# A change to a kernel

A Trainium2 kernel in Tile for eight cores. Each change is traced through the code before it is run; then its result is given, and at the end why.

## The inputs

From the reference program:

~~~python
D_MODEL = 1024
BATCH = 1
SEQ = 2048
DEPTH = 2
N_MIXERS = 3
BLOCK = 128
NORM_EPS = 1e-6
SB_HEADS = 16
SB_HEAD_DIM = 64
SB_WIDTH = SB_HEADS * SB_HEAD_DIM
MLA_HEADS = 8
MLA_NOPE_DIM = 128
MLA_ROPE_DIM = 64
MLA_QK_DIM = MLA_NOPE_DIM + MLA_ROPE_DIM
MLA_V_DIM = 128
MLA_Q_RANK = 256
MLA_KV_RANK = 128
MLA_WIDTH = MLA_HEADS * MLA_V_DIM
ROPE_THETA = 10000.0
SWA_HEADS = 16
SWA_KV_HEADS = 4
SWA_GROUP = SWA_HEADS // SWA_KV_HEADS
SWA_HEAD_DIM = 64
SWA_WINDOW = 128
SWA_WIDTH = SWA_HEADS * SWA_HEAD_DIM
kernel_name = 'hybrid_sb_mla_swa_gated_trunk'
_drawn_inputs = setup_float32
def setup_float32(seed: int = 0) -> dict:
    key = jax.random.key(0)
    ks = jax.random.split(key, 24)
    sb_in = 4 * SB_WIDTH
    mla_in = MLA_Q_RANK + MLA_KV_RANK + MLA_ROPE_DIM + MLA_WIDTH
    swa_in = SWA_WIDTH + 2 * SWA_KV_HEADS * SWA_HEAD_DIM + SWA_WIDTH
    return {
        'x': jax.random.normal(ks[0], (BATCH, SEQ, D_MODEL), jnp.float32),
        'l0_norm': _gain(ks[1], D_MODEL),
        'l0_w_in': _dense(ks[2], D_MODEL, sb_in),
        'l0_w_out': _dense(ks[3], SB_WIDTH, D_MODEL),
        'l1_norm': _gain(ks[4], D_MODEL),
        'l1_w_in': _dense(ks[5], D_MODEL, mla_in),
        'l1_q_a_norm': _gain(ks[6], MLA_Q_RANK),
        'l1_w_uq': _dense(ks[7], MLA_Q_RANK, MLA_HEADS * MLA_QK_DIM),
        'l1_kv_a_norm': _gain(ks[8], MLA_KV_RANK),
        'l1_w_ukv': _dense(ks[9], MLA_KV_RANK, MLA_HEADS * (MLA_NOPE_DIM + MLA_V_DIM)),
        'l1_q_head_norm': _gain(ks[10], MLA_QK_DIM),
        'l1_k_head_norm': _gain(ks[11], MLA_QK_DIM),
        'l1_w_out': _dense(ks[12], MLA_WIDTH, D_MODEL),
        'l2_norm': _gain(ks[13], D_MODEL),
        'l2_w_in': _dense(ks[14], D_MODEL, swa_in),
        'l2_q_head_norm': _gain(ks[15], SWA_HEAD_DIM),
        'l2_k_head_norm': _gain(ks[16], SWA_HEAD_DIM),
        'l2_sinks': 0.5 * jax.random.normal(ks[17], (SWA_HEADS,), jnp.float32),
        'l2_w_out': _dense(ks[18], SWA_WIDTH, D_MODEL),
        'l3_norm': _gain(ks[19], D_MODEL),
        'l3_w_in': _dense(ks[20], D_MODEL, sb_in),
        'l3_w_out': _dense(ks[21], SB_WIDTH, D_MODEL),
    }
def setup_float32(seed=0):
    import zlib
    import numpy as np
    out = dict(_drawn_inputs(seed))
    spreads = {}
    factors = {'l0_norm': 4.636,
     'l1_norm': 8.0,
     'l1_q_a_norm': 8.0,
     'l1_kv_a_norm': 8.0,
     'l1_q_head_norm': 8.0,
     'l1_k_head_norm': 8.0}
    for name, (base, spread) in spreads.items():
        noise = np.random.default_rng([zlib.crc32(name.encode()), seed]).standard_normal(out[name].shape)
        drawn = base * np.exp(spread * noise) if base else spread * noise
        out[name] = __import__('jax').numpy.asarray(drawn.astype(out[name].dtype))
    for name, factor in factors.items():
        out[name] = (out[name] * factor).astype(out[name].dtype)
    return out
def setup_inputs():
    return {k: jnp.asarray(v).astype(jnp.bfloat16) for k, v in setup_float32(0).items()}
~~~

## The kernel

This version passes the check below.

~~~python
import math
import numpy as np
import ml_dtypes
import concourse.bass as bass
from concourse import mybir
AF = mybir.ActivationFunctionType
OP = mybir.AluOpType
AX = mybir.AxisListType
BF = mybir.dt.bfloat16
F16 = mybir.dt.float16
F32 = mybir.dt.float32
I32 = mybir.dt.int32
GROUPS = [list(range(8))]
S = 2048
D = 1024
EPS = 1e-6
CORES = ("core_a", "core_b", "hbm")
def input_shard_spec():
    return {
        "l1_w_uq": (None, CORES),
        "l1_w_ukv": (None, CORES),
    }
class _Off:
    def __init__(self, t, lo):
        self.t, self.lo = t, lo
    def __getitem__(self, idx):
        a, b, c = idx
        return self.t[a, b, c.start - self.lo:c.stop - self.lo]
def _consts():
    ident = np.eye(128, dtype=np.float32)
    i = np.arange(128)
    tri = np.where(i[:, None] > i[None, :], -1.0, 0.0).astype(np.float32)
    neg8 = np.full((128, 128), -1.0, np.float32)
    ones = np.ones((128, 128), np.float32)
    sel = np.zeros((128, 128), np.float32)
    sel[:64] = 1.0
    fold = np.tile(np.eye(64, dtype=np.float32), (2, 2))
    c = np.concatenate([ident, tri, neg8, ones, sel, fold], axis=1)
    half = 32
    inv = (10000.0 ** (-np.arange(half, dtype=np.float32) / half)).astype(np.float32)
    ang = inv[:, None] * np.arange(S, dtype=np.float32)[None, :]
    cos, sin = np.cos(ang), np.sin(ang)
    cs = np.concatenate([cos, cos, -sin, sin], axis=0).astype(np.float32)
    causal = np.where(i[None, :] <= i[:, None], 0.0, -1.0e9).astype(np.float32)
    dif = np.eye(128, dtype=np.float32) - np.eye(128, k=-1, dtype=np.float32)
    nxt = np.zeros((128, 128), np.float32)
    nxt[0, 127] = -1.0
    upper = np.triu(np.ones((128, 128), np.float32), 1)
    return np.concatenate([c, causal, dif, nxt, upper], axis=1).astype(ml_dtypes.bfloat16), cs
class _Fill:
    def __init__(self):
        self.gens = []
    def add(self, *gens):
        self.gens.extend(gens)
    def step(self, n=1):
        while n and self.gens:
            try:
                next(self.gens[0])
                n -= 1
            except StopIteration:
                self.gens.pop(0)
    def drain(self):
        self.step(10 ** 9)
def take(g, n):
    for _ in range(n):
        next(g, None)
        yield
def _space(n):
    for _ in range(n):
        yield
def kernel(tc, ins, outs):
    nc = tc.nc
    x = ins["x"]
    out = outs[0]
    c_np, cs_np = _consts()
    c_dram = nc.inline_tensor(c_np)
    cs_dram = nc.inline_tensor(cs_np)
    csh_dram = nc.inline_tensor(cs_np.astype(np.float16))
    pid = nc.sync.partition_id()
    with tc.sbuf_pool(name="cst", bufs=1) as cst, \
         tc.sbuf_pool(name="wp", bufs=1) as wp, \
         tc.sbuf_pool(name="act", bufs=1) as act, \
         tc.sbuf_pool(name="wk", bufs=2) as wk, \
         tc.sbuf_pool(name="lp", bufs=13) as lp, \
         tc.psum_pool(name="pz", bufs=2) as pz, \
         tc.psum_pool(name="pm", bufs=2) as pm, \
         tc.psum_pool(name="po", bufs=2) as po, \
         tc.manual_schedule():
        warm = cst.tile([128, 2], F32, name="warm")
        nc.vector.memset(warm[:], 0.0)
        nc.scalar.activation(warm[:, 0:1], warm[:, 1:2], AF.Softplus)
        xn = []
        for a in range(2):
            t = act.tile([128, D], BF, name=f"xn{a}")
            for b in range(2):
                nc.sync.dma_start(out=t[b * 64:(b + 1) * 64, :], in_=x[0, bass.ds(pid * 64 + (2 * a + b) * 512, 64), :])
            xn.append(t)
        g0 = cst.tile([128, 8], BF, name="g0")
        nc.sync.dma_start(g0[:], ins["l0_norm"][:].rearrange("(k p) -> p k", p=128))
        cb = cst.tile([128, 10 * 128], BF, name="cb")
        nc.sync.dma_start(cb[:], c_dram[:, :])
        ident, tri, ones, sel, fold = (cb[:, 0:128], cb[:, 128:256], cb[:, 384:512], cb[:, 512:640], cb[:, 640:768])
        causal = cb[:, 768:896]
        dif = cb[:, 896:1024]
        nxt = cb[:, 1024:1152]
        upper = cb[:, 1152:1280]
        w0 = wp.tile([128, 8, 512], BF, name="w0", tag="w0")
        def load_w0(js):
            for j in js:
                nc.sync.dma_start(
                    out=w0[:, :, j * 128:(j + 1) * 128],
                    in_=ins["l0_w_in"][:, bass.ds(pid * 128 + j * 1024, 128)].rearrange("(k p) f -> p k f", p=128))
        load_w0((0,))
        identf = cst.tile([128, 128], F32, name="identf")
        rmask = cst.tile([128, 8, 16], F32, name="rmask")
        nc.gpsimd.memset(rmask[:], 1.0)
        nc.gpsimd.memset(rmask[:, :, 0:1], 0.0)
        c64 = cst.tile([128, 1], F16, name="c64")
        nc.vector.memset(c64[:], 0.5)
        onesf = cst.tile([128, 128], F32, name="onesf")
        nc.gpsimd.memset(onesf[:], 1.0)
        def rstd(dst, ssq, dim, shape, extra=1.0):
            xs = wk.tile(shape, F32, name=f"nx{len(cnt)}", tag=f"nx{shape[1]}", bufs=1)
            t = wk.tile(shape, F32, name=f"nt{len(cnt)}", tag=f"nt{shape[1]}", bufs=1)
            cnt.append(0)
            g = 1.0 / 0.375 ** 2
            nc.vector.tensor_scalar(xs[:], ssq, g / dim, g * EPS, OP.mult, OP.add)
            nc.vector.tensor_scalar(dst.bitcast(I32), xs[:].bitcast(I32), -0.5, 1597463007.0, OP.mult, OP.add)
            nc.vector.tensor_tensor(t[:], dst, dst, OP.mult)
            nc.vector.tensor_tensor(t[:], t[:], xs[:], OP.mult)
            nc.vector.scalar_tensor_tensor(t[:], t[:], -10.0 / 3.0, t[:], OP.add, OP.mult)
            nc.vector.scalar_tensor_tensor(dst, t[:], 5.0, dst, OP.add, OP.mult)
        cnt = []
        xh = [lp.tile([128, 8, 128], F16, name=f"xh{a}", tag="L") for a in range(2)]
        x01 = wp.tile([128, 2, 8, 8, 64], F16, name="x01", tag="x01")
        x23 = wp.tile([128, 2, 8, 8, 64], F16, name="x23", tag="x23")
        xc = [x01[:, 0], x01[:, 1], x23[:, 0], x23[:, 1]]
        def gather_x(c):
            with tc.collective(replica_groups=GROUPS, shared_outs=[xc[c]], sems=1) as cc:
                (r,) = cc.sems
                inc = cc.remote_dma_broadcast_einops(xc[c], xh[c // 2][:, :, (c % 2) * 64:(c % 2) * 64 + 64], remote_sem=r, repeat="R p k t -> S p R k t")
                cc.wait_inc(r, inc, acquire=[xc[c]])
        s0 = wk.tile([128, 2], F32, name="s0", tag="s0", bufs=1)
        r0 = wk.tile([128, 2], F32, name="r0", tag="r0", bufs=1)
        for a in range(2):
            junk = lp.tile([128, D], BF, name=f"junk{a}", tag="L")
            nc.scalar.activation(junk[:], xn[a][:], AF.Square, accum_out=s0[:, a:a + 1])
        for a in range(2):
            rstd(r0[:, a:a + 1], s0[:, a:a + 1], D, [128, 1])
            dh = wk.tile([128, 128], F16, name=f"dh{a}", tag="dg", bufs=6)
            dl = wk.tile([128, 128], F16, name=f"dl{a}", tag="dg", bufs=6)
            nc.vector.tensor_scalar(dh[:], ident, r0[:, a:a + 1], None, OP.mult)
            nc.vector.scalar_tensor_tensor(dl[:], ident, r0[:, a:a + 1], dh[:], OP.mult, OP.subtract)
            t = xn[a]
            for q in range(2):
                pp = pm.tile([128, 4, 128], F32, name=f"xt{a}{q}", tag="mm")
                for k in range(4):
                    kk = q * 4 + k
                    nc.tensor.matmul(pp[:, k, :], t[:, kk * 128:(kk + 1) * 128], dh[:], start=True, stop=False)
                    nc.tensor.matmul(pp[:, k, :], t[:, kk * 128:(kk + 1) * 128], dl[:], start=False, stop=True)
                qs = slice(q * 4, q * 4 + 4)
                nc.vector.tensor_tensor(xh[a][:, qs, :], pp[:], g0[:, qs].unsqueeze(2).to_broadcast([128, 4, 128]), OP.mult)
            gather_x(2 * a)
            if a == 0:
                nc.gpsimd.tensor_copy(w0[0:1, 0, 128:512:128], xh[0][0:1, 7, 0:3])
                load_w0((1, 3, 2))
            gather_x(2 * a + 1)
        qT = act.tile([128, S], F16, name="qT")
        kT = act.tile([128, S], F16, name="kT")
        sg = act.tile([128, S], F16, name="sg")
        v = act.tile([128, 16, 128], F16, name="v")
        dv = act.tile([128, 20, 128], F16, name="dv")
        v0n = act.tile([128, 128], F16, name="v0n")
        v0b = act.tile([128, 128], F32, name="v0b")
        og = act.tile([128, S], F16, name="og")
        nc.vector.memset(v0n[:], 0.0)
        mode = ["B", 0]
        def ps_tile(shape, name):
            if mode[0] == "A":
                mode[1] += 1
                if mode[1] % 3 == 0:
                    return po.tile(shape, F32, name=name, tag="o")
            return pm.tile(shape, F32, name=name, tag="mm")
        def proj0(c):
            cs = slice(c * 512, (c + 1) * 512)
            xT = xc[c]
            for n, (j, dst) in enumerate(((0, qT), (1, kT), (3, sg))):
                pp = ps_tile([128, 512], f"pj{c}{j}")
                for k in range(8):
                    nc.tensor.matmul(pp[:], w0[:, k, j * 128:(j + 1) * 128], xT[:, :, k, :], start=(k == 0), stop=(k == 7))
                    if k == 3:
                        yield
                nc.vector.tensor_copy(dst[:, cs], pp[:])
                yield
            pv = ps_tile([128, 4, 128], f"pv{c}")
            for t in range(4):
                for k in range(8):
                    for e in range(2):
                        nc.tensor.matmul(pv[e * 64:(e + 1) * 64, t, :], xT[:, t * 2 + e, k, :], w0[:, k, 256:384],
                                         start=(k == 0), stop=(k == 7), skip_group_check=True)
                if t == 1:
                    yield
            nc.vector.tensor_copy(v[:, c * 4:c * 4 + 4, :], pv[:])
            yield
            if c == 0:
                nc.vector.tensor_scalar(v0n[0:1, :], v[0:1, 0, :], -1.0, None, OP.mult)
                pb = pm.tile([128, 128], F32, name="pb", tag="mm")
                nc.tensor.matmul(pb[:], ones, v0n[:], start=True, stop=True)
                nc.vector.tensor_copy(v0b[:], pb[:])
            lo = 4 * c - 1 if c else 0
            for part in range(2 if c else 1):
                if part:
                    pd = pm.tile([128, 128], F32, name=f"pd{c}1", tag="mm")
                    blocks = [4 * c - 1]
                else:
                    pd = pm.tile([128, 4, 128], F32, name=f"pd{c}0", tag="mm")
                    blocks = range(4 * c, 4 * c + 4)
                for b in blocks:
                    dst = pd[:] if part else pd[:, b - 4 * c, :]
                    end = b == 4 * c + 3
                    nc.tensor.matmul(dst, dif, v[:, b, :], start=True, stop=end)
                    if not end:
                        nc.tensor.matmul(dst, nxt, v[:, b + 1, :], start=False, stop=True)
                if part:
                    nc.vector.tensor_copy(dv[:, c * 5 - 1, :], pd[:])
                else:
                    nc.vector.tensor_copy(dv[:, c * 5:c * 5 + 4, :], pd[:])
            yield
        L = {}
        W = {}
        A = {}
        TH = {}
        SL = {}
        OA = {}
        def phase_a(c):
            R = 4 * c + 4
            C = po.tile([128, 4, 2, 16], F32, name=f"C{c}", tag="o")
            nc.vector.memset(C[:], 0.0)
            def colsum(j):
                lt = L[c, j]
                for tb in range(max(0, j - 4 * c), 4):
                    for h in range(2):
                        nc.tensor.matmul(C[:, tb, h, R - 1 - j:R - j], lt[:, h, tb * 128:(tb + 1) * 128], ones[:, 0:1], start=True, stop=True)
            for j in range(4 * c + 3, -1, -1):
                lo = max(0, j - 4 * c) * 128
                ts = slice(c * 512 + lo, (c + 1) * 512)
                z = pz.tile([128, 2, 512], F32, name=f"za{c}_{j}", tag="z")
                for h in range(2):
                    hp = slice(h * 64, h * 64 + 64)
                    nc.tensor.matmul(z[:, h, lo:512], kT[hp, j * 128:(j + 1) * 128], qT[hp, ts], start=True, stop=True)
                if lo and c == 0:
                    lt = lp.tile([128, 2, 512], F16, name=f"L{c}_{j}", tag="L")
                elif lo:
                    lt = _Off(lp.tile([128, 2, 512 - lo], F16, name=f"L{c}_{j}", tag=f"L{lo}", bufs=1), lo)
                else:
                    lt = lp.tile([128, 2, 512], F16, name=f"L{c}_{j}", tag="L")
                nc.scalar.activation(lt[:, :, lo:512], z[:, :, lo:512], AF.Softplus, scale=0.125)
                if j >= 4 * c:
                    blk = lt[:, :, lo:lo + 128]
                    nc.gpsimd.affine_select(out=blk, in_=blk, pattern=[[0, 2], [1, 128]], compare_op=OP.is_gt, fill=0.0,
                                            base=0, channel_multiplier=-1)
                L[c, j] = lt
                if j + 2 <= 4 * c + 3:
                    colsum(j + 2)
                yield
            colsum(1)
            colsum(0)
            cum = wk.tile([128, 128], F32, name=f"cum{c}", tag="cum", bufs=2)
            nc.vector.tensor_tensor_scan(cum[:], rmask[:].rearrange("p a r -> p (a r)"), C[:].rearrange("p t h r -> p (t h r)"), 0.0,
                                         OP.mult, OP.add)
            W[c] = cum
            yield
        def phase_b(c):
            R = 4 * c + 4
            w = wk.tile([128, 4, 2, 17], F32, name=f"w{c}", tag="w", bufs=2)
            acc = wk.tile([128, 4, 2, 64], F32, name=f"acc{c}", tag="acc", bufs=2)
            ah = wk.tile([128, 4, 128], F16, name=f"ah{c}", tag="ah", bufs=2)
            A[c] = ah
            pend = []
            def setup():
                wv = w[:].rearrange("p t h r -> p (t h) r")
                nc.gpsimd.memset(wv[:, :, 0:1], 1.0)
                nc.scalar.activation(wv[:, :, 1:R + 1], W[c][:].rearrange("p (a r) -> p a r", a=8)[:, :, 0:R], AF.Exp, scale=-1.0)
                nc.vector.tensor_tensor(acc[:], v0b[:].rearrange("p (h d) -> p h d", h=2).unsqueeze(1).to_broadcast([128, 4, 2, 64]),
                                        w[:, :, :, R:R + 1].to_broadcast([128, 4, 2, 64]), OP.mult)
                nc.gpsimd.tensor_tensor(acc[:], acc[:], v[:, 4 * c:4 * c + 4, :].rearrange("p t (h d) -> p t h d", h=2), OP.add)
            def av(j, at):
                i = j - 4 * c
                lo = max(0, i)
                o = po.tile([128, 4, 2, 64], F32, name=f"o{c}_{j}", tag="o")
                jc, ji = j // 4, j % 4
                slot = jc * 5 + (3 if i == 3 else 4 if ji == 3 else ji)
                for tb in range(lo, 4):
                    for h in range(2):
                        nc.tensor.matmul(o[:, tb, h, :], at[:, h, tb * 128:(tb + 1) * 128], dv[:, slot, h * 64:(h + 1) * 64],
                                         start=True, stop=True)
                tmp = wk.tile([128, 4, 2, 64], F32, name=f"tm{c}_{j}", tag="tmp", bufs=3)
                nc.vector.tensor_tensor(tmp[:, lo:4], o[:, lo:4], w[:, lo:4, :, R - 1 - j:R - j].to_broadcast([128, 4 - lo, 2, 64]),
                                        OP.mult)
                dst = acc[:, lo:4] if j else ah[:].rearrange("p t (h d) -> p t h d", h=2)
                (nc.vector if j % 4 == 1 and c >= 2 else nc.gpsimd).tensor_tensor(dst, acc[:, lo:4], tmp[:, lo:4], OP.add)
            for j in range(4 * c + 3, -1, -1):
                i = j - 4 * c
                lo = max(0, i) * 128
                z = pz.tile([128, 2, 512], F32, name=f"zb{c}_{j}", tag="z")
                lt = L.pop((c, j))
                for h in range(2):
                    nc.tensor.matmul(z[:, h, lo:512], tri, lt[:, h, lo:512], start=True, stop=True)
                at = wk.tile([128, 2, 512], F16, name=f"at{c}_{j}", tag="at", bufs=3)
                nc.scalar.activation(at[:, :, lo:512], z[:, :, lo:512], AF.Exp)
                if i >= 0:
                    blk = at[:, :, lo:lo + 128]
                    nc.vector.tensor_tensor(blk, blk, upper.unsqueeze(1).to_broadcast([128, 2, 128]), OP.mult)
                if j == 4 * c + 2:
                    setup()
                pend.append((j, at))
                if len(pend) > 2:
                    av(*pend.pop(0))
                yield
            av(*pend.pop(0))
            th = wk.tile([128, 512], F16, name=f"th{c}", tag="th")
            nc.scalar.activation(th[:], sg[:, c * 512:(c + 1) * 512], AF.Tanh, scale=0.5)
            TH[c] = th
            yield
            av(*pend.pop(0))
        def finish_b(c):
            cs = slice(c * 512, (c + 1) * 512)
            sl = wk.tile([128, 512], F16, name=f"sl{c}", tag="sl")
            SL[c] = sl
            nc.vector.scalar_tensor_tensor(sl[:], TH[c][:], 1.0, sg[:, cs], OP.add, OP.mult)
            yield
        def finish_c(c):
            cs = slice(c * 512, (c + 1) * 512)
            sl = SL[c]
            ah = A[c]
            ot = pm.tile([128, 4, 128], F32, name=f"ot{c}", tag="mm")
            for t in range(4):
                nc.tensor.matmul(ot[:, t, :], ah[:, t, :], ident, start=True, stop=True)
            nc.vector.scalar_tensor_tensor(og[:, cs], ot[:].rearrange("p t f -> p (t f)"), 0.5, sl[:], OP.mult, OP.mult)
            OA[c] = exchange(f"oa{c}", og[:, cs].rearrange("p (s f) -> p s f", s=8), rearrange="R p S f -> S p R f",
                             shape=[128, 8, 64], bufs=2)
            yield
        def exchange(name, src, dt=F16, rearrange=None, repeat=None, shape=None, dst=None, tag=None, bufs=1):
            if dst is None:
                dst = wp.tile(shape, dt, name=name, tag=tag or "x" + name[:2], bufs=bufs)[:]
            with tc.collective(replica_groups=GROUPS, shared_outs=[dst], sems=1) as cc:
                (r,) = cc.sems
                inc = cc.remote_dma_broadcast_einops(dst, src, remote_sem=r, rearrange=rearrange, repeat=repeat)
                cc.wait_inc(r, inc, acquire=[dst])
            return dst
        wq = wp.tile([128, 2, 256], BF, name="wq")
        wkv = wp.tile([128, 256], BF, name="wkv")
        w1 = wp.tile([128, 8, 1536], BF, name="w1", tag="w1")
        wo0 = wp.tile([128, 8, D], BF, name="wo0", tag="wo")
        csk = cst.tile([128, 4, 64], F32, name="csk")
        gqa = cst.tile([128, 2], BF, name="gqa")
        gkva = cst.tile([128, 1], BF, name="gkva")
        g1 = cst.tile([128, 8], BF, name="g1")
        gn = cst.tile([128, 1], F32, name="gn")
        K = {}
        def hold(dst, srct):
            nc.gpsimd.tensor_copy(dst, srct)
        def load_small():
            uq = ins["l1_w_uq"][:, :].rearrange("(k p) f -> p k f", p=128)
            nc.sync.dma_start(out=wq[:, :, 0:192], in_=uq)
            nc.sync.dma_start(out=wq[:, :, 192:224], in_=uq[:, :, 160:192])
            nc.sync.dma_start(out=wq[:, :, 224:256], in_=uq[:, :, 128:160])
            nc.sync.dma_start(out=wkv[:], in_=ins["l1_w_ukv"][:, :])
            nc.sync.dma_start(gqa[:], ins["l1_q_a_norm"][:].rearrange("(k p) -> p k", p=128))
            nc.sync.dma_start(gkva[:], ins["l1_kv_a_norm"][:].rearrange("(k p) -> p k", p=128))
            nc.sync.dma_start(g1[:], ins["l1_norm"][:].rearrange("(k p) -> p k", p=128))
            nc.sync.dma_start(identf[:], id_dram[:, :])
            for c in range(4):
                nc.sync.dma_start(csk[:, c, :], cs_dram[:, bass.ds(pid * 64 + c * 512, 64)])
            rope_parts = [(128, 192), (160, 192), (128, 160)]
            for name, src_name, parts in (("gqn", "l1_q_head_norm", [(0, 128)]), ("gkn", "l1_k_head_norm", [(0, 128)]),
                                          ("gqr", "l1_q_head_norm", rope_parts), ("gkr", "l1_k_head_norm", rope_parts)):
                t = cst.tile([128, 1], BF, name=name)
                p = 0
                for a, b in parts:
                    nc.sync.dma_start(t[p:p + b - a, :], ins[src_name][a:b].unsqueeze(1))
                    p += b - a
                K[name] = t
        def convert_small():
            for name in ("gqn", "gkn", "gqr", "gkr"):
                t32 = cst.tile([128, 1], F32, name=name + "f")
                nc.gpsimd.tensor_copy(t32[:], K[name][:])
                K[name] = t32
            nc.gpsimd.tensor_tensor(gn[:], K["gqn"][:], K["gkn"][:], OP.mult)
            nc.gpsimd.tensor_scalar(csk[:], csk[:], K["gkr"][:, 0:1], None, OP.mult)
            nc.gpsimd.tensor_tensor(gn[:], K["gqn"][:], K["gkn"][:], OP.mult)
        def load_wo(dst, name):
            for q in range(4):
                nc.sync.dma_start(out=dst[:, 2 * q:2 * q + 2, :],
                                  in_=ins[name][256 * q:256 * q + 256, :].rearrange("(k p) f -> p k f", p=128))
        def load_w1():
            wi = ins["l1_w_in"][:, :].rearrange("(k p) f -> p k f", p=128)
            nc.sync.dma_start(out=w1[:, :, 0:448], in_=wi[:, :, 0:448])
            nc.sync.dma_start(out=w1[:, :, 448:480], in_=wi[:, :, 416:448])
            nc.sync.dma_start(out=w1[:, :, 480:512], in_=wi[:, :, 384:416])
            for q in range(4):
                nc.sync.dma_start(out=w1[:, :, 512 + 256 * q:768 + 256 * q], in_=wi[:, :, 448 + 256 * q:704 + 256 * q])
        gm = og
        X = {}
        G = {}
        def late_tiles():
            nonlocal x1, vm, qn, qr, kn, kr
            t = wp.tile([128, 4096], F16, name="late", tag="w0")
            x1 = t[:, 0:2048].rearrange("p (c m t) -> p c m t", c=4, m=8)
            vm = t[:, 2048:4096].rearrange("p (b f) -> p b f", b=16)
            t = wp.tile([128, 4, 2048], F16, name="qk", tag="x23")
            qn, qr, kn, kr = (t[:, i] for i in range(4))
        x1 = vm = qn = qr = kn = kr = None
        def mla_in(c):
            oa = OA[c]
            a, e = c // 2, c % 2
            tail = c == 3
            sq = wk.tile([128, 8, 64], BF, name=f"sq1{c}", tag="sq1", bufs=1)
            x1g = wk.tile([128, 8, 64], F16, name=f"x1g{c}", tag="x1g", bufs=2)
            pp = ps_tile([128, 8, 64], f"op{c}")
            for m in range(8):
                nc.tensor.matmul(pp[:, m, :], xn[a][:, m * 128:(m + 1) * 128], ident[:, e * 64:e * 64 + 64], start=True, stop=False)
                for k in range(8):
                    nc.tensor.matmul(pp[:, m, :], wo0[:, k, m * 128:(m + 1) * 128], oa[:, k, :], start=False, stop=(k == 7))
                if m == 3:
                    yield
            nc.vector.tensor_tensor(x1g[:], pp[:], g1[:].unsqueeze(2).to_broadcast([128, 8, 64]), OP.mult)
            nc.scalar.activation(sq[:], pp[:], AF.Square)
            (nc.scalar.copy if tail else nc.vector.tensor_copy)(x1[:, c], pp[:])
            yield
            r1 = wk.tile([128, 64], F32, name=f"r1{c}", tag="r1", bufs=2)
            pay = wk.tile([128, 5, 64], F16, name=f"pay{c}", tag="pay", bufs=1)
            gt = wk.tile([128, 8, 64], F16, name=f"gt{c}", tag="gt", bufs=3)
            pl = ps_tile([128, 4, 64], f"pl{c}")
            for m in range(4):
                for k in range(8):
                    nc.tensor.matmul(pl[:, m, :], w1[:, k, m * 128:(m + 1) * 128], x1g[:, k, :], start=(k == 0), stop=(k == 7))
            yield
            ps = ps_tile([128, 64], f"ssq1{c}")
            for k in range(8):
                nc.tensor.matmul(ps[:], ones, sq[:, k, :], start=(k == 0), stop=(k == 7))
            rstd(r1[:], ps[:], D, [128, 64])
            lat = wk.tile([128, 4, 64], F32, name=f"lat{c}", tag="lat", bufs=1)
            nc.vector.tensor_tensor(lat[:], pl[:], r1[:].unsqueeze(1).to_broadcast([128, 4, 64]), OP.mult)
            sq2 = wk.tile([128, 4, 64], BF, name=f"sq2{c}", tag="sq2", bufs=1)
            nc.vector.tensor_tensor(sq2[:], lat[:], lat[:], OP.mult)
            kc = wk.tile([128, 64], F16, name=f"kc{c}", tag="kc", bufs=1)
            nc.vector.tensor_tensor(kc[:], lat[:, 3, :], csk[:, c, :], OP.mult)
            pg = ps_tile([128, 8, 64], f"pg{c}")
            def gates(ms):
                for m in ms:
                    for k in range(8):
                        nc.tensor.matmul(pg[:, m, :], w1[:, k, 512 + m * 128:512 + (m + 1) * 128], x1g[:, k, :],
                                         start=(k == 0), stop=(k == 7))
            gates(range(4))
            yield
            gates(range(4, 8))
            if not tail:
                nc.vector.tensor_tensor(gt[:], pg[:], r1[:].unsqueeze(1).to_broadcast([128, 8, 64]), OP.mult)
            yield
            ps2 = ps_tile([128, 4, 64], f"ssq2{c}")
            nc.tensor.matmul(ps2[:, 0, :], ones, sq2[:, 0, :], start=True, stop=False)
            nc.tensor.matmul(ps2[:, 0, :], ones, sq2[:, 1, :], start=False, stop=True)
            nc.tensor.matmul(ps2[:, 1, :], ones, sq2[:, 2, :], start=True, stop=False)
            nc.tensor.matmul(ps2[:, 1, :], ones, sq2[:, 2, :], start=False, stop=True)
            nc.tensor.matmul(ps2[:, 2, :], sel, sq2[:, 3, :], start=True, stop=True)
            nc.tensor.matmul(ps2[:, 3, :], fold, kc[:], start=True, stop=True)
            r2 = wk.tile([128, 128], F32, name=f"r2{c}", tag="r2", bufs=1)
            nc.vector.tensor_scalar(pay[:, 4, :], ps2[:, 2, :], 1.0 / 64, None, OP.mult)
            nc.vector.tensor_copy(pay[:, 3, :], ps2[:, 3, :])
            rstd(r2[:], ps2[:, 0:2, :].rearrange("p a b -> p (a b)"), 256, [128, 128])
            for m in range(2):
                nc.vector.scalar_tensor_tensor(pay[:, m, :], lat[:, m, :], gqa[:, m:m + 1], r2[:, 0:64], OP.mult, OP.mult)
            nc.vector.scalar_tensor_tensor(pay[:, 2, :], lat[:, 2, :], gkva[:, 0:1], r2[:, 64:128], OP.mult, OP.mult)
            X[c] = exchange(f"la{c}", pay[:], repeat="R p f t -> S p R f t", shape=[128, 8, 5, 64], bufs=2)
            if tail:
                nc.vector.tensor_tensor(gt[:], pg[:], r1[:].unsqueeze(1).to_broadcast([128, 8, 64]), OP.mult)
            G[c] = gt
            yield
        def mla_gate(c):
            gt = G[c]
            tt = wk.tile([128, 8, 64], F16, name=f"tt{c}", tag="tt", bufs=1)
            nc.scalar.activation(tt[:], gt[:], AF.Tanh, scale=0.5)
            nc.vector.scalar_tensor_tensor(gt[:], tt[:], 1.0, gt[:], OP.add, OP.mult)
            G[c] = exchange(f"ga{c}", gt[:], rearrange="R p S f -> S p R f", shape=[128, 8, 64], bufs=4)
            yield
        sc = 1.0 / math.sqrt(192.0)
        rqc = act.tile([128, 16], F32, name="rqc")
        CSQ = {}
        def up_ps(c, shape, name):
            if c < 3:
                return ps_tile(shape, name)
            return pz.tile(shape, F32, name=name, tag="z")
        def load_csq(c):
            CSQ[c] = wk.tile([128, 512], F32, name=f"csq{c}", tag="csq", bufs=1)
            nc.sync.dma_start(CSQ[c][:], cs_dram[:, c * 512:(c + 1) * 512])
        def mla_up(c):
            la = X[c]
            tail = c == 3
            cs = slice(c * 512, (c + 1) * 512)
            csq = CSQ.pop(c)
            kv = wk.tile([128, 2, 8, 64], F16, name=f"kv{c}", tag="kv", bufs=1)
            (nc.vector if tail else nc.gpsimd).tensor_copy(kv[:, 0], la[:, :, 2, :])
            (nc.vector if tail else nc.gpsimd).tensor_copy(kv[:, 1], la[:, :, 4, :])
            kvl, pe = (kv[:, i].rearrange("p r t -> p (r t)") for i in range(2))
            pn = up_ps(c, [128, 512], f"pn{c}")
            for k in range(2):
                nc.tensor.matmul(pn[:], wq[:, k, 0:128], la[:, :, k, :], start=(k == 0), stop=(k == 1))
            s1 = wk.tile([128, 512], BF, name=f"s1{c}", tag="th")
            nc.scalar.activation(s1[:], pn[:], AF.Square)
            nc.scalar.activation(qn[:, cs], pn[:], AF.Copy, scale=gn[:, 0:1])
            pr = up_ps(c, [128, 512], f"pr{c}")
            for k in range(2):
                nc.tensor.matmul(pr[:], wq[:, k, 128:256], la[:, :, k, :], start=(k == 0), stop=(k == 1))
            s2 = wk.tile([128, 512], BF, name=f"s2{c}", tag="sl")
            nc.scalar.activation(s2[:], pr[:], AF.Square)
            nc.vector.scalar_tensor_tensor(qr[:, cs], pr[:], K["gqr"][:, 0:1], csq[:], OP.mult, OP.mult)
            if c < 3:
                load_csq(c + 1)
            yield
            pk = up_ps(c, [128, 512], f"pkn{c}")
            nc.tensor.matmul(pk[:], wkv[:, 0:128], la[:, :, 2, :], start=True, stop=True)
            s3 = wk.tile([128, 512], BF, name=f"s3{c}", tag="th")
            nc.scalar.activation(s3[:], pk[:], AF.Square)
            kt = wk.tile([128, 512], F32, name=f"kt{c}", tag="tmp", bufs=3)
            (nc.vector.tensor_copy if c == 1 else nc.scalar.copy)(kt[:], pk[:])
            yield
            ps = up_ps(c, [128, 8], f"psq{c}")
            for t in range(4):
                ts = slice(t * 128, (t + 1) * 128)
                nc.tensor.matmul(ps[:, t:t + 1], s1[:, ts], ones[:, 0:1], start=True, stop=False)
                nc.tensor.matmul(ps[:, t:t + 1], s2[:, ts], sel[:, 0:1], start=False, stop=True)
                nc.tensor.matmul(ps[:, 4 + t:5 + t], s3[:, ts], ones[:, 0:1], start=True, stop=False)
                nc.tensor.matmul(ps[:, 4 + t:5 + t], pe[:, ts], c64[:], start=False, stop=True)
            rr = wk.tile([128, 8], F32, name=f"rr{c}", tag="rr")
            rstd(rr[:], ps[:], 192, [128, 8])
            dgs = []
            for t in range(4):
                dgk = wk.tile([128, 128], F32, name=f"dgk{c}{t}", tag="dgk", bufs=4)
                nc.vector.tensor_scalar(dgk[:], identf[:], rr[:, 4 + t:5 + t], None, OP.mult)
                dgs.append(dgk)
            nc.vector.tensor_scalar(rqc[:, c * 4:c * 4 + 4], rr[:, 0:4], sc, None, OP.mult)
            pv = up_ps(c, [128, 4, 128], f"pvm{c}")
            for t in range(4):
                nc.tensor.matmul(pv[:, t, :], kvl[:, t * 128:(t + 1) * 128], wkv[:, 128:256], start=True, stop=True)
            (nc.scalar.copy if tail else nc.vector.tensor_copy)(vm[:, c * 4:c * 4 + 4, :], pv[:])
            yield
            yield
            prk = up_ps(c, [128, 512], f"prk{c}")
            for t in range(4):
                nc.tensor.matmul(prk[:, t * 128:(t + 1) * 128], onesf[:], dgs[t][:], start=True, stop=True)
            nc.vector.tensor_tensor(kn[:, cs], kt[:], prk[:], OP.mult)
            nc.vector.tensor_tensor(kr[:, cs].rearrange("p (a b) -> p a b", a=8), la[:, :, 3, :],
                                    prk[:].rearrange("p (a b) -> p a b", a=8), OP.mult)
            yield
        P = {}
        def attn_s(tb, u):
            n = (tb + 1) * 128
            ts = slice(tb * 128, (tb + 1) * 128)
            w = min(1024, n - u * 1024)
            if u == 0:
                P[tb] = (wk.tile([128, 2], F32, name=f"nm{tb}", tag="nm", bufs=12), wk.tile([128, 2], F32, name=f"sm{tb}", tag="sm", bufs=12), [])
            nm, sm, p = P[tb]
            if n <= 512:
                z = pm.tile([128, 512], F32, name=f"s{tb}_{u}", tag="mm")
            else:
                z = pz.tile([128, 1024], F32, name=f"s{tb}_{u}", tag="z")
            for b in range(0, w, 512):
                e = min(512, w - b)
                ks = slice(u * 1024 + b, u * 1024 + b + e)
                last = u * 1024 + b + e == n
                nc.tensor.matmul(z[:, b:b + e], qn[:, ts], kn[:, ks], start=True, stop=False)
                nc.tensor.matmul(z[:, b:b + e], qr[:, ts], kr[:, ks], start=False, stop=not last)
                if last:
                    nc.tensor.matmul(z[:, b + e - 128:b + e], ident, causal, start=False, stop=True)
            mx = wk.tile([128, 1], F32, name=f"mx{tb}{u}", tag="mx")
            nc.vector.reduce_max(mx[:], z[:, 0:w], axis=AX.X)
            nc.vector.tensor_scalar(nm[:, u:u + 1], mx[:], rqc[:, tb:tb + 1], -1.0, OP.mult, OP.mult)
            pu = lp.tile([128, 1024], F16, name=f"p{tb}_{u}", tag="L")
            p.append(pu)
            nc.scalar.activation(pu[:, 0:w], z[:, 0:w], AF.Exp, bias=nm[:, u:u + 1], scale=rqc[:, tb:tb + 1],
                                 accum_out=sm[:, u:u + 1])
        def attn_n1(tb):
            nm, sm, p = P[tb]
            dg = []
            f = nn = None
            if len(p) == 2:
                nn = wk.tile([128, 1], F32, name=f"nn{tb}", tag="nn", bufs=10)
                nc.vector.tensor_tensor(nn[:], nm[:, 0:1], nm[:, 1:2], OP.min)
                f = wk.tile([128, 2], F32, name=f"f{tb}", tag="f", bufs=10)
            P[tb] = (nm, sm, p, dg, f, nn)
        def attn_n2(tb):
            nm, sm, p, dg, f, nn = P[tb]
            if f is not None:
                nc.scalar.activation(f[:], nm[:], AF.Exp, bias=nn[:, 0:1], scale=-1.0)
        def attn_n3(tb):
            nm, sm, p, dg, f, nn = P[tb]
            dg.extend(wk.tile([128, 128], F16, name=f"dg{tb}{u}", tag="dg", bufs=6) for u in range(len(p)))
            rs = wk.tile([128, 2], F32, name=f"rs{tb}", tag="rs", bufs=4)
            if f is not None:
                nc.vector.tensor_tensor(sm[:], sm[:], f[:], OP.mult)
                nc.vector.tensor_tensor(rs[:, 0:1], sm[:, 0:1], sm[:, 1:2], OP.add)
                nc.vector.reciprocal(rs[:, 0:1], rs[:, 0:1])
                for u in range(2):
                    nc.vector.tensor_scalar(dg[u][:], ident, f[:, u:u + 1], rs[:, 0:1], OP.mult, OP.mult)
            else:
                nc.vector.reciprocal(rs[:, 0:1], sm[:, 0:1])
                nc.vector.tensor_scalar(dg[0][:], ident, rs[:, 0:1], None, OP.mult)
        O = {}
        def attn_t(tb, u):
            p, dg = P[tb][2:4]
            nb = min(8, tb + 1 - 8 * u)
            pt = lp.tile([128, 8, 128], F16, name=f"pt{tb}_{u}", tag="L")
            for b0 in range(0, nb, 4):
                b1 = min(nb, b0 + 4)
                pp = pm.tile([128, 4, 128], F32, name=f"tp{tb}_{u}{b0}", tag="mm")
                for b in range(b0, b1):
                    nc.tensor.matmul(pp[:, b - b0, :], p[u][:, b * 128:(b + 1) * 128], dg[u][:], start=True, stop=True)
                (nc.scalar.copy if b0 == 0 else nc.vector.tensor_copy)(pt[:, b0:b1, :], pp[:, 0:b1 - b0, :])
            O[tb, u] = pt
        def attn_o(tb, u):
            pt = O.pop((tb, u))
            nb = min(8, tb + 1 - 8 * u)
            if u == 0:
                O[tb] = po.tile([128, 128], F32, name=f"om{tb}", tag="o")
            o = O[tb]
            last = u == tb // 8
            for b in range(nb):
                nc.tensor.matmul(o[:], vm[:, 8 * u + b, :], pt[:, b, :], start=(u == 0 and b == 0), stop=(last and b == nb - 1))
            if last:
                ts = slice(tb * 128, (tb + 1) * 128)
                nc.vector.scalar_tensor_tensor(gm[:, ts], o[:], 0.5, G[tb // 4][:].rearrange("p r t -> p (r t)")[:, (tb % 4) * 128:(tb % 4 + 1) * 128], OP.mult, OP.mult)
        def units_of(tbs):
            return [(tb, u) for tb in tbs for u in range(tb // 8 + 1)]
        def attn_first(tbs):
            prev = None
            for tb, u in units_of(tbs):
                if prev is not None:
                    attn_n2(prev)
                    prev = None
                attn_s(tb, u)
                if u == tb // 8:
                    attn_n1(tb)
                    prev = tb
                yield
            attn_n2(prev)
        def attn_second(tbs):
            us = units_of(tbs)
            n = len(us)
            for k in range(n + 2):
                if k < n and us[k][1] == 0:
                    attn_n3(us[k][0])
                if 1 <= k <= n:
                    attn_t(*us[k - 1])
                if k >= 2:
                    attn_o(*us[k - 2])
                yield
        def attn(tbs, lag=4):
            a, b = attn_first(tbs), attn_second(tbs)
            n = len(units_of(tbs))
            for k in range(n + lag + 2):
                if k >= lag - 1:
                    next(b, None)
                if k <= n:
                    next(a, None)
                yield
        def mla_out(c):
            ob = exchange(f"ob{c}", gm[:, c * 512:(c + 1) * 512].rearrange("p (s f) -> p s f", s=8),
                          rearrange="R p S f -> S p R f", shape=[128, 8, 64], tag="xoa", bufs=2)
            yield
            if c % 2 == 0:
                YB[0] = wp.tile([128, 2, 8, 512], BF, name=f"yb{c}", tag=("wo", "w1")[c // 2])
            pp = po.tile([128, 512], F32, name=f"fo{c}", tag="o")
            for m in range(4):
                for n in range(2):
                    nc.tensor.matmul(pp[n * 64:n * 64 + 64, m * 128:(m + 1) * 128], x1[:, c, n * 4 + m, :], ident,
                                     start=(m == 0), stop=False, skip_group_check=True)
            yield
            for k in range(8):
                for n in range(2):
                    nc.tensor.matmul(pp[n * 64:n * 64 + 64, :], ob[:, k, :], wo1[:, k, n * 512:(n + 1) * 512],
                                     start=False, stop=(k == 7), skip_group_check=True)
                if k == 3:
                    yield
            y = wk.tile([128, 512], BF, name=f"y{c}", tag="ah", bufs=2)
            nc.vector.tensor_copy(y[:], pp[:])
            ya = exchange(f"ya{c}", y[:], dt=BF, repeat="R p f -> S p R f", dst=YB[0][:, c % 2])
            for n in range(2):
                nc.sync.dma_start(out=out[0, c * 512:(c + 1) * 512, n * 512:(n + 1) * 512].rearrange("(r t) f -> t r f", r=8),
                                  in_=ya[n * 64:n * 64 + 64])
            yield
        YB = [None]
        id_dram = nc.inline_tensor(np.eye(128, dtype=np.float32))
        F = _Fill()
        def main(gen, n):
            for _ in gen:
                F.step(n)
        def step(g, n=1):
            for _ in range(n):
                next(g, None)
        p0, p1, p2, p3 = (proj0(c) for c in range(4))
        step(p0, 8)
        mode[0] = "A"
        F.add(p0, p1)
        main(phase_a(0), 2)
        F.drain()
        hold(wq[0:1, 0, 0:1], x23[0:1, 1, 0, 0, 0:1])
        load_small()
        hold(wo0[0:1, :, 0:1], x23[0:1, 1, 0, 0, 0:8].unsqueeze(2))
        load_wo(wo0, "l0_w_out")
        hold(w1[0:1, 0, 0:1536:256], x23[0:1, 1, 0, 0, 0:6])
        load_w1()
        wo1 = wp.tile([128, 8, D], BF, name="wo1", tag="x01")
        load_wo(wo1, "l1_w_out")
        F.add(p2)
        main(phase_a(1), 1)
        convert_small()
        mode[0] = "B"
        F.add(take(p3, 5))
        main(phase_b(0), 1)
        F.drain()
        F.add(finish_b(0), take(p3, 1), finish_c(0))
        main(phase_b(1), 1)
        F.drain()
        mode[0] = "A"
        load_csq(0)
        step(p3, 1)
        F.add(finish_b(1), p3)
        def after_p3():
            late_tiles()
            yield
        F.add(finish_c(1), after_p3(), _space(1), mla_in(0))
        main(phase_a(2), 1)
        mode[0] = "B"
        u0, i1 = mla_up(0), mla_in(1)
        F.add(mla_gate(0), take(i1, 5), take(u0, 2), i1, u0)
        main(phase_b(2), 1)
        F.drain()
        mode[0] = "A"
        F.add(finish_b(2), mla_up(1), finish_c(2), _space(1), mla_in(2))
        main(phase_a(3), 1)
        mode[0] = "B"
        a0 = attn(range(4))
        F.add(mla_gate(1), mla_gate(2), take(a0, 3), mla_up(2), a0)
        main(phase_b(3), 1)
        F.drain()
        mode[0] = "A"
        m3, u3, o0, o1, o2, o3 = mla_in(3), mla_up(3), mla_out(0), mla_out(1), mla_out(2), mla_out(3)
        s1, t1 = attn_first(range(4, 12)), attn_second(range(4, 12))
        step(o0)
        step(s1, 2)
        F.add(finish_b(3), finish_c(3))
        F.drain()
        step(s1, 3)
        for _ in m3:
            step(s1)
            step(t1)
        F.add(mla_gate(3))
        F.drain()
        step(s1, 1)
        step(o0)
        step(s1, 9)
        step(t1, 1)
        step(o0)
        step(t1, 1)
        step(u3)
        step(t1, 2)
        step(o1)
        step(o0, 9)
        step(u3)
        step(t1, 2)
        step(u3)
        step(o1)
        step(t1, 1)
        step(o1)
        step(u3, 3)
        att = attn((15, 14, 13, 12))
        step(t1, 1)
        step(att, 1)
        step(t1, 1)
        step(o1, 9)
        step(att, 1)
        step(t1, 9)
        step(o2)
        step(att, 3)
        step(o2, 9)
        step(att, 99)
        step(o3, 9)
~~~

## The check

Each version is built for the chip and then run in the instruction-level simulator with its race detector on. The run must end, and the outputs must be finite and agree with the reference within bounds. A version can fail by a data race, a semaphore race, a deadlock, NaN or inf, wrong values, a read of memory that it has not written, or a refusal by the build. The simulator fills memory that was never written with NaN and refuses most reads of bytes that still belong to an earlier tile. Tile gives a tile its slot at its first write; tiles of one tag take their slots in the order in which the code first writes them, while other ready work may be reordered; a deadlock over slots is found when the kernel is built. The race detector takes semaphore waits and drains, with what follows from them, as order. Queue order serves between TensorE's matmuls and transposes, except in the row-tile case below; on another engine it does not order a compute instruction's write after an earlier compute instruction's read, whatever the distance. It also counts as data races, when nothing orders them, two engines on one PSUM bank and 32-partition quadrant, reads included; two matmuls from different row tiles of one tiling mode into one bank and quadrant; and two Pool instructions in which different Q7 cores both read or both write the same 16 partitions, the cores being counted from each operand's start partition. A wait on an engine's compute instruction covers its earlier compute instructions. Most reads of SBUF or PSUM bytes last written under another tensor's name are refused, padding included.

## Change 1, to the kernel above

~~~diff
--- before.py
+++ after.py
@@ -176,6 +176,8 @@
         nc.vector.memset(v0n[:], 0.0)
         mode = ["B", 0]
         def ps_tile(shape, name):
+            if mode[0] == "C":
+                return po.tile(shape, F32, name=name, tag="o")
             if mode[0] == "A":
                 mode[1] += 1
                 if mode[1] % 3 == 0:
@@ -298,7 +300,7 @@
                 nc.vector.tensor_tensor(tmp[:, lo:4], o[:, lo:4], w[:, lo:4, :, R - 1 - j:R - j].to_broadcast([128, 4 - lo, 2, 64]),
                                         OP.mult)
                 dst = acc[:, lo:4] if j else ah[:].rearrange("p t (h d) -> p t h d", h=2)
-                (nc.vector if j % 4 == 1 and c >= 2 else nc.gpsimd).tensor_tensor(dst, acc[:, lo:4], tmp[:, lo:4], OP.add)
+                (nc.vector if (j % 4 == 1 and c >= 2) or (c == 3 and j == 0) else nc.gpsimd).tensor_tensor(dst, acc[:, lo:4], tmp[:, lo:4], OP.add)
             for j in range(4 * c + 3, -1, -1):
                 i = j - 4 * c
                 lo = max(0, i) * 128
@@ -436,7 +438,7 @@
                 for k in range(8):
                     nc.tensor.matmul(pl[:, m, :], w1[:, k, m * 128:(m + 1) * 128], x1g[:, k, :], start=(k == 0), stop=(k == 7))
             yield
-            ps = ps_tile([128, 64], f"ssq1{c}")
+            ps = (pm.tile([128, 64], F32, name=f"ssq1{c}", tag="mm") if tail else ps_tile([128, 64], f"ssq1{c}"))
             for k in range(8):
                 nc.tensor.matmul(ps[:], ones, sq[:, k, :], start=(k == 0), stop=(k == 7))
             rstd(r1[:], ps[:], D, [128, 64])
@@ -455,8 +457,7 @@
             gates(range(4))
             yield
             gates(range(4, 8))
-            if not tail:
-                nc.vector.tensor_tensor(gt[:], pg[:], r1[:].unsqueeze(1).to_broadcast([128, 8, 64]), OP.mult)
+            nc.vector.tensor_tensor(gt[:], pg[:], r1[:].unsqueeze(1).to_broadcast([128, 8, 64]), OP.mult)
             yield
             ps2 = ps_tile([128, 4, 64], f"ssq2{c}")
             nc.tensor.matmul(ps2[:, 0, :], ones, sq2[:, 0, :], start=True, stop=False)
@@ -473,8 +474,6 @@
                 nc.vector.scalar_tensor_tensor(pay[:, m, :], lat[:, m, :], gqa[:, m:m + 1], r2[:, 0:64], OP.mult, OP.mult)
             nc.vector.scalar_tensor_tensor(pay[:, 2, :], lat[:, 2, :], gkva[:, 0:1], r2[:, 64:128], OP.mult, OP.mult)
             X[c] = exchange(f"la{c}", pay[:], repeat="R p f t -> S p R f t", shape=[128, 8, 5, 64], bufs=2)
-            if tail:
-                nc.vector.tensor_tensor(gt[:], pg[:], r1[:].unsqueeze(1).to_broadcast([128, 8, 64]), OP.mult)
             G[c] = gt
             yield
         def mla_gate(c):
@@ -598,14 +597,13 @@
             dg.extend(wk.tile([128, 128], F16, name=f"dg{tb}{u}", tag="dg", bufs=6) for u in range(len(p)))
             rs = wk.tile([128, 2], F32, name=f"rs{tb}", tag="rs", bufs=4)
             if f is not None:
-                nc.vector.tensor_tensor(sm[:], sm[:], f[:], OP.mult)
-                nc.vector.tensor_tensor(rs[:, 0:1], sm[:, 0:1], sm[:, 1:2], OP.add)
+                nc.vector.scalar_tensor_tensor(sm[:], sm[:], 1.0, f[:], OP.mult, OP.mult, accum_out=rs[:, 0:1])
                 nc.vector.reciprocal(rs[:, 0:1], rs[:, 0:1])
                 for u in range(2):
-                    nc.vector.tensor_scalar(dg[u][:], ident, f[:, u:u + 1], rs[:, 0:1], OP.mult, OP.mult)
+                    nc.gpsimd.tensor_scalar(dg[u][:], ident, f[:, u:u + 1], rs[:, 0:1], OP.mult, OP.mult)
             else:
                 nc.vector.reciprocal(rs[:, 0:1], sm[:, 0:1])
-                nc.vector.tensor_scalar(dg[0][:], ident, rs[:, 0:1], None, OP.mult)
+                (nc.gpsimd if tb >= 4 else nc.vector).tensor_scalar(dg[0][:], ident, rs[:, 0:1], None, OP.mult)
         O = {}
         def attn_t(tb, u):
             p, dg = P[tb][2:4]
@@ -744,45 +742,14 @@
         F.add(mla_gate(1), mla_gate(2), take(a0, 3), mla_up(2), a0)
         main(phase_b(3), 1)
         F.drain()
-        mode[0] = "A"
+        mode[0] = "C"
         m3, u3, o0, o1, o2, o3 = mla_in(3), mla_up(3), mla_out(0), mla_out(1), mla_out(2), mla_out(3)
         s1, t1 = attn_first(range(4, 12)), attn_second(range(4, 12))
-        step(o0)
-        step(s1, 2)
-        F.add(finish_b(3), finish_c(3))
-        F.drain()
-        step(s1, 3)
-        for _ in m3:
-            step(s1)
-            step(t1)
-        F.add(mla_gate(3))
-        F.drain()
-        step(s1, 1)
-        step(o0)
-        step(s1, 9)
-        step(t1, 1)
-        step(o0)
-        step(t1, 1)
-        step(u3)
-        step(t1, 2)
-        step(o1)
-        step(o0, 9)
-        step(u3)
-        step(t1, 2)
-        step(u3)
-        step(o1)
-        step(t1, 1)
-        step(o1)
-        step(u3, 3)
         att = attn((15, 14, 13, 12))
-        step(t1, 1)
-        step(att, 1)
-        step(t1, 1)
-        step(o1, 9)
-        step(att, 1)
-        step(t1, 9)
-        step(o2)
-        step(att, 3)
-        step(o2, 9)
-        step(att, 99)
-        step(o3, 9)
+        seq = [(o0, 1), (s1, 3), (finish_b(3), 9), (finish_c(3), 9), (s1, 2),
+               (m3, 1), (t1, 1), (m3, 1), (t1, 1), (s1, 1), (m3, 1), (t1, 1), (m3, 1), (t1, 1), (m3, 1), (t1, 1), (m3, 9),
+               (mla_gate(3), 9), (s1, 2), (t1, 1), (o0, 1), (s1, 1), (o0, 9), (o1, 1), (u3, 1), (t1, 1), (u3, 1), (s1, 1), (u3, 1),
+               (t1, 1), (s1, 1), (u3, 9), (att, 1), (t1, 1), (s1, 9), (o1, 1), (att, 1), (t1, 1), (o1, 9), (att, 1), (t1, 2),
+               (att, 1), (t1, 9), (o2, 1), (att, 3), (o2, 9), (att, 99), (o3, 9)]
+        for g, n in seq:
+            step(g, n)
~~~

### Trace

1. The hunks in order.
 - `ps_tile` gains mode "C": every such tile goes to `po`, tag "o" (two banks).
 - `av`: the add for c=3, j=0 moves from Pool to Vector; it writes `ah`.
 - `mla_in`: `ssq1` for the tail goes to `pm`, tag "mm".
 - `mla_in`: `gt` of the tail is computed right after the gates, and the later copy of that line goes.
 - `attn_n3`: product and sum become one `scalar_tensor_tensor` with `accum_out=rs[:, 0:1]`; `dg` is built on Pool for tb >= 4.
 - The tail: the loop over `m3` with `step(s1)`/`step(t1)` becomes a list `seq` of (generator, count) pairs.

2. The add in `av`. Operands are `acc` and `tmp`, both SBUF fp32, and `dst` is the fp16 `ah` in SBUF. Vector may take them. The earlier adds into `acc` on Pool are tracked by Tile through the tile names, so a semaphore orders them. For c=3 and j=0 `lo` is 0, and all of `ah` is written. Closed by `acc[:, lo:4], tmp[:, lo:4]`, which are written in earlier lines.

3. `ssq1`, `gt` and the order of tag "o". Tail first writes in `seq`: `op3`, then `pl3`, then `om4` (t1 trip k=2), then `pg3`, then `om5`.
 With two slots, `op3` has 0 and `pl3` has 1. `om4` takes 0 after the reads of `op3`, which end in the second m3 step.
 `pg3` takes 0 after the read of `om4`, which stands before `lat` on Vector. `lat` needs `r1`, which needs `ssq1`; that tile is now in "mm" and so does not queue behind `om4` on tag "o". `lat` stands before `pg` in the code.
 Could `om4` block? It needs `pt4`, `vm` and `G[1]`, all from earlier code. No cycle appears here. `gt` early reads `pg` after all eight gate groups, and `r1` is written above. Closed.

4. `attn_n3` operands. `nc.gpsimd.tensor_scalar(dg[u][:], ident, f[:, u:u + 1], rs[:, 0:1], ...)` reads only SBUF: `ident` bf16, `f` and `rs` fp32 of shape [128, 1]. Pool cannot reach PSUM by the Trainium skill's PSUM page, but no PSUM operand is present.
 In the fused line, (sm * 1.0) * f summed over two columns gives the same denominator as before. Legality closes. What remains is who writes `f`, `sm` and `rs` before this read, which depends on `seq`.

5. Who writes `f`. `attn_n1(tb)` only makes the tile: `f = wk.tile([128, 2], F32, name=f"f{tb}", tag="f", bufs=10)`. The only write is in `attn_n2`: `nc.scalar.activation(f[:], nm[:], AF.Exp, ...)`. In `attn_first`, `attn_n1(tb)` runs in the step of the last unit of tb and sets `prev = tb`; `attn_n2(prev)` runs at the start of the next step. So `f8` is written one s1 step after unit (8,1).
 `units_of(range(4, 12))` = (4,0), (5,0), (6,0), (7,0), (8,0), (8,1), (9,0), (9,1), ... twelve units. The indices matter: index 4 is (8,0), index 5 is (8,1).

6. Question: does t1 reach `attn_n3(8)` only after `attn_n2(8)`? The s1 steps by `seq`:
 - (s1, 3): units (4,0), (5,0), (6,0).
 - (s1, 2): units (7,0), (8,0). The step for (8,0) calls `attn_n2(7)`, sets `prev = None`, and does not call n1, as u=0 differs from 8//8=1.
 - (s1, 1), between the second and third m3 entries: unit (8,1), then `attn_n1(8)`, `prev = 8`, yield.
 - The next s1 entry is (s1, 2), after `(mla_gate(3), 9)`. Only there does `attn_n2(8)` run.

 The t1 steps before that entry:
 - after m3 entry 1: k=0, n3(4).
 - after m3 entry 2: k=1, n3(5), t(4,0).
 - after m3 entry 3: k=2, n3(6), t(5,0), o(4,0).
 - after m3 entry 4: k=3, n3(7), t(6,0), o(5,0).
 - after m3 entry 5: k=4, `us[4]` = (8,0) with u = 0, so `attn_n3(8)`.

 Five t1 steps stand between the first (m3, 1) and (m3, 9), so k=4 is run before `attn_n2(8)` is traced.

7. What `attn_n3(8)` does then. `P[8]` already has six entries, since `attn_n1(8)` ran in s1 step 6, so `nm, sm, p, dg, f, nn = P[tb]` unpacks without a Python error. `f is not None` holds. The line `nc.vector.scalar_tensor_tensor(sm[:], sm[:], 1.0, f[:], OP.mult, OP.mult, accum_out=rs[:, 0:1])` reads `f8` with no write traced under that name. The two Pool `tensor_scalar` lines read `f8` as well. Nothing in program order can order a later write ahead of this read: Tile treats the later activation as a write after the read.

8. Cross-check against the removed schedule. There s1 had taken 2 + 3 steps before the m3 loop, and each m3 trip took one s1 step and then one t1 step. `mla_in` yields six times, so before k=4 (fifth trip) s1 stood at 10 steps, and `attn_n2(8)` had run at step 7. The old order kept the write first; the new one has s1 at step 6 when k=4 runs. This count agrees with the passing version and isolates the change.

9. Nature of the failure. `f8` has no first write, so it has no slot of its own, and any bytes behind it were never written under that name. The tag "f" is used only by tb >= 8 blocks, so this is the first tile of that tag and no older `f` tile could supply bytes. The read is of never-written memory. If such a read went through it would give NaN in `sm`, `rs` and `dg`, but the refused read comes first.

10. The remaining places.
 - Tag "xoa" (two slots): ob0, oa3, ob1, ob2, ob3 in order; `(o0, 9)` precedes `(o1, 1)`, m3 ends before o2, and `(o1, 9)` precedes o3. No cycle.
 - `ob1` reads `gm` columns 512:1024, complete after o(7,0) at k=5; that t1 step precedes `(o1, 1)`. Closed.
 - `dg` has six slots; at k=4 dg7, dg80 and dg81 are still to be used. Fits.
 - `yb0` takes the "wo" slot at `(o0, 1)` after m3 has ended its reads of `wo0`. Closed.
 - tb 9: n3(9) is k=6, and the s1 steps before it number 9 ((s1, 2), then (s1, 1)), so `attn_n2(9)` has run at step 9. Only tb 8 is out of order among these first ones.

11. Weighing. The slot orders, the engine moves and the fused sum all close. One fault is certain on every schedule, because it is in the traced program order: `attn_n3(8)` reads `f8` one s1 step before `attn_n2(8)` writes it. The forecast is a read of memory that was never written, met either when the build handles the unallocated tile or when the simulator refuses the read.

Verdict before the run: it reads memory that it has not written, or goes out of bounds (chance of passing: 3 in 100).

### Result

The version read memory that it had not written, or went out of bounds.

~~~text
concourse.bass_interp.WorkerFailure: Worker process crashed during simulation: 1 (exit code 1), 2 (exit code 1), 3 (exit code 1), 4 (exit code 1), 5 (exit code 1), 6 (exit code 1), 7 (exit code 1), 8 (exit code 1)
Worker 1 raised RuntimeError: Attempt to read data for sbuf tensor f8_3197 (id: 356) accessed memory that's uninitialized
(The other workers' errors are in this exception's `raised`, and on stderr.)
~~~

## Trying a fix

Steps 5 to 7 of the trace found this fault: the message's tensor `f8_3197`, read uninitialized, is the `f8` that `attn_n3(8)` reads before `attn_n2(8)`. A repair can place the seventh s1 step ahead of the fifth t1 step; moving one from the later `(s1, 2)` keeps every later count.

~~~diff
--- before.py
+++ after.py
@@ -748,6 +748,6 @@
         att = attn((15, 14, 13, 12))
         seq = [(o0, 1), (s1, 3), (finish_b(3), 9), (finish_c(3), 9), (s1, 2),
-               (m3, 1), (t1, 1), (m3, 1), (t1, 1), (s1, 1), (m3, 1), (t1, 1), (m3, 1), (t1, 1), (m3, 1), (t1, 1), (m3, 9),
-               (mla_gate(3), 9), (s1, 2), (t1, 1), (o0, 1), (s1, 1), (o0, 9), (o1, 1), (u3, 1), (t1, 1), (u3, 1), (s1, 1), (u3, 1),
+               (m3, 1), (t1, 1), (m3, 1), (t1, 1), (s1, 1), (m3, 1), (t1, 1), (m3, 1), (t1, 1), (m3, 1), (s1, 1), (t1, 1), (m3, 9),
+               (mla_gate(3), 9), (s1, 1), (t1, 1), (o0, 1), (s1, 1), (o0, 9), (o1, 1), (u3, 1), (t1, 1), (u3, 1), (s1, 1), (u3, 1),
                (t1, 1), (s1, 1), (u3, 9), (att, 1), (t1, 1), (s1, 9), (o1, 1), (att, 1), (t1, 1), (o1, 9), (att, 1), (t1, 2),
                (att, 1), (t1, 9), (o2, 1), (att, 3), (o2, 9), (att, 99), (o3, 9)]
~~~

`attn_n2(8)` now runs in s1 step 7, before t1 reaches k=4. For blocks 9, 10 and 11 the writes stand at steps 9, 11 and 13, before k=6, 8 and 10. Unit (9,0) is only brought forward: its "z" tile is read in its own step, and its "L" tile stays far below 13 live ones. The remaining risk is what the first fault hid, chiefly the fused sum through `accum_out`. Chance of passing: 87 in 100.

The patched version passed the check.

The run confirms that `f8` is written before it is read and that no second fault stood behind the first, in the simulator; the patched version was not run on a chip. It cures the order and keeps every hunk, though no run tested one alone. It gives up little: unit (9,0) now precedes `(m3, 9)` and `mla_gate(3)`. `attn_n3` still relies on hand-kept counts in `seq`.

## Why change 1 failed

The rule deciding the case is the check's own: most reads of memory not yet written are refused, as the Vector read of `f8` is here. Tile follows traced order, so an activation traced later becomes a write after the read and cannot supply it.

The readers' dependence on `f` is old. The removed loop `for _ in m3:` protected it: 5 + 5 = 10 s1 steps preceded k = 4.

A chip would be harmed too: stale bytes would scale block 8's sums and `dg` (not run).

The trace in hindsight. Step 6 decided it, and its counts recompute.

Step 9 is false in "`f8` has no first write, so it has no slot of its own": `attn_n2(8)` writes it at s1 step 7, and the message names it as a placed tensor. Step 10 is false in "`yb0` takes the "wo" slot at `(o0, 1)`": only the tile() call stands there; the first write is the `ya0` exchange within `(o0, 9)`, still after m3.

Step 11 left open whether the build or the simulator would refuse; the message settles the simulator. The patched version moves one s1 step in `seq` and passes with the slot orders of steps 3 and 10 unchanged, so those raised no second fault.

To carry over. When a hand-interleaved schedule of generators is rewritten, count for each tile passed between two generators the step of its writer and of its first reader, including writers deferred by one step, as `attn_n2(prev)` is here.
